# A change to a kernel

A Trainium2 kernel in Tile. Each change is traced through the code before it is run; then its result is given, and at the end why.

## The inputs

From the reference program:

~~~python
D_MODEL = 2048
BATCH = 1
SEQ = 256
DEPTH = 1
MEM_LEN = 256
RMS_EPS = 1e-6
MLSTM_HEADS = 4
MLSTM_WIDTH = D_MODEL // 2
MLSTM_V_DIM = MLSTM_WIDTH // MLSTM_HEADS
MLSTM_QK_DIM = MLSTM_V_DIM // 2
MLSTM_QK_WIDTH = MLSTM_HEADS * MLSTM_QK_DIM
MLSTM_CHUNK = 64
GATE_SOFTCAP = 15.0
RWKV_WIDTH = D_MODEL // 2
RWKV_HEAD = 64
RWKV_HEADS = RWKV_WIDTH // RWKV_HEAD
RWKV_DECAY_RANK = 64
RWKV_A_RANK = 64
RWKV_GATE_RANK = 160
RWKV_GN_EPS = 64e-5
MLSTM_COLS = (MLSTM_QK_WIDTH, MLSTM_QK_WIDTH, MLSTM_WIDTH, MLSTM_WIDTH, MLSTM_HEADS, MLSTM_HEADS)
RWKV_COLS = (RWKV_WIDTH, RWKV_WIDTH, RWKV_WIDTH, RWKV_DECAY_RANK, RWKV_A_RANK, RWKV_GATE_RANK)
MLSTM_TOTAL = sum(MLSTM_COLS)
RWKV_TOTAL = sum(RWKV_COLS)
GATE_TOTAL = 2 * D_MODEL
IN_COLS = MLSTM_TOTAL + RWKV_TOTAL + GATE_TOTAL
XATTN_HEADS = 4
XATTN_HEAD_DIM = 128
XATTN_WIDTH = XATTN_HEADS * XATTN_HEAD_DIM
D_FF = 4 * D_MODEL
CONV_WIDTH = 3
kernel_name = "hybrid_mlstm_rwkv7_gated_xattn_convffn"
~~~

The reference program's inputs, by name, type and shape:

~~~text
x: float32 [1, 256, 2048]
mem: float32 [1, 256, 2048]
mix_pre_norm: float32 [1, 2048]
w_in: float32 [1, 2048, 10536]
mlstm_b_i: float32 [1, 4]
mlstm_b_f: float32 [1, 4]
mlstm_head_norm: float32 [1, 1024]
rwkv_mu: float32 [1, 3360]
rwkv_w0: float32 [1, 1024]
rwkv_w_up: float32 [1, 64, 1024]
rwkv_a0: float32 [1, 1024]
rwkv_a_up: float32 [1, 64, 1024]
rwkv_g_up: float32 [1, 160, 1024]
rwkv_k_k: float32 [1, 1024]
rwkv_k_a: float32 [1, 1024]
rwkv_r_k: float32 [1, 16, 64]
rwkv_ln_g: float32 [1, 1024]
rwkv_ln_b: float32 [1, 1024]
w_branch_a: float32 [1, 1024, 2048]
w_branch_b: float32 [1, 1024, 2048]
w_mix_out: float32 [1, 2048, 2048]
mix_post_norm: float32 [1, 2048]
xattn_pre_norm: float32 [1, 2048]
mem_norm: float32 [1, 2048]
xattn_wq: float32 [1, 2048, 512]
xattn_wkv: float32 [1, 2048, 1024]
xattn_wo: float32 [1, 512, 2048]
xattn_post_norm: float32 [1, 2048]
ffn_pre_norm: float32 [1, 2048]
ffn_w_up: float32 [1, 2048, 16384]
ffn_conv_w: float32 [1, 3, 16384]
ffn_conv_b: float32 [1, 16384]
ffn_w_down: float32 [1, 8192, 2048]
ffn_post_norm: float32 [1, 2048]
~~~

## The kernel

This version passes the check below. Parts that the changes do not touch are left out, as marked.

~~~python
import math
from contextlib import ExitStack
import numpy as np
import concourse.bass as bass
import concourse.tile as tile
from concourse import mybir
F32 = mybir.dt.float32
F32R = mybir.dt.float32r
AF = mybir.ActivationFunctionType
ALU = mybir.AluOpType
AX = mybir.AxisListType
P = 128
D = 2048
S = 256
KD = D // P
EPS = 1e-6
GN_EPS = 64e-5
# ... lines 18 to 40 left out
        self.eng, self.fixed, self.per, self.spent = eng, fixed, per, 0.0
# ... lines 42 to 52 left out
class Spread:
# ... lines 54 to 56 left out
        self.bulk, self.back, self.chains = [], [], []
# ... lines 58 to 71 left out
    def add(self, gen, chain=0, phase=0, back=False, ahead_of=None):
        s = {"gen": gen, "done": False, "gap": chain, "next": self.tick + phase}
        if ahead_of in self.back:
            self.back.insert(self.back.index(ahead_of), s)
        else:
            (self.chains if chain else self.back if back else self.bulk).append(s)
        return s
# ... lines 79 to 96 left out
        for _ in range(n):
# ... lines 98 to 101 left out
    def need(self, s):
        while s and not s["done"]:
            if s in self.bulk:
                self._piece(self.bulk[0])
            elif s in self.back:
                self._piece(self.back[0])
            else:
                self._piece(s)
# ... lines 110 to 113 left out
def _layer(ctx, tc, nc, d, dbg):
    act, dve = Meter(nc.scalar, 200.0, 0.83), Meter(nc.vector, 70.0, 1.04)
    pool, pe, sp = nc.gpsimd, nc.tensor, nc.sync
    side = Spread(act, dve)
    cp = ctx.enter_context(tc.tile_pool(name="cp", bufs=1))
# ... lines 119 to 121 left out
    def U(name, shape=None, dt=F32):
        return mp.tile(shape or [P, 8, S], dt, tag="U", bufs=7, name=name)
    def T2(name, shape=None, dt=F32):
        return mp.tile(shape or [P, 2, S], dt, tag="T2", bufs=6, name=name)
# ... lines 126 to 129 left out
    def C(name, tag, shape=None, dt=F32):
        return mp.tile(shape or [P, S], dt, tag=tag, bufs=1, name=name)
    def small(name, shape, bufs=2):
        return mp.tile(shape, F32, tag="sm_" + name, bufs=bufs, name=name)
    def acc(name, shape=None):
        return pp.tile(shape or [P, 512], F32, tag="acc", bufs=4, name=name)
    def aux(name, shape=None):
        return pp.tile(shape or [P, 512], F32, tag="aux", bufs=4, name=name)
    def mm(out, lhsT, rhs, start=True, stop=True):
        pe.matmul(out, lhsT, rhs, start=start, stop=stop, skip_group_check=True)
    def keep_warm(n):
        q = aux("warm", [P, P])
        for _ in range(n):
# ... lines 143 to 150 left out
    def pcol(n, i=0, w=1):
        return par[:, PC[n] + i:PC[n] + i + w]
    def ccol(n, w, o=0):
        return con[:, CC[n] + o:CC[n] + o + w]
    ident = ccol("id", 128)
    E2 = [slice(0, 64), slice(64, 128)]
# ... lines 157 to 174 left out
    def rstd_of(out, ss, n, eps=EPS):
        v = small("var", [P, 8])[:, 0:out.shape[1]]
        dve.tensor_scalar(v, ss, 1.0 / n, eps, op0=ALU.mult, op1=ALU.add)
        pool.tensor_tensor(out, v, mhalf[:, 0:out.shape[1]], op=ALU.pow)
# ... lines 179 to 184 left out
    def split_gain(hi, lo, src, g):
        act.activation(hi, src, AF.Identity, scale=g)
        dve.scalar_tensor_tensor(lo, src, g, hi, op0=ALU.mult, op1=ALU.subtract)
    def bc(ap, n):
        return ap.unsqueeze(1).broadcast_to((ap.shape[0], n, ap.shape[1]))
    class Stat:
# ... lines 191 to 199 left out
        def add(self, src):
            if self.n == 0:
                self.start()
                act.activation(self.acc, src, AF.Square)
            else:
                q = self.square()
                act.activation(q, src, AF.Square)
                dve.tensor_add(self.acc, self.acc, q)
            self.n += 1
        def fold(self):
            dve.tensor_add(self.acc[:, 0], self.acc[:, 0], self.acc[:, 1])
        def last(self, src, tag, meanwhile):
            self.fold()
            sq = C("sql", tag, [P, 2, S])
# ... lines 214 to 249 left out
    def block(kind, srcs, xs, evac, before=None, cols=512, pool_=None, pre=None, bankwise=False, tail=0):
        blocks.append(dict(kind=kind, srcs=srcs, xs=xs, evac=evac, before=before, cols=cols,
                           pool=pool_ or acc, pre=pre, task=None, bankwise=bankwise, tail=tail))
# ... lines 253 to 473 left out
    M, tasks = {}, {}
# ... lines 475 to 509 left out
    def sm_rest(wa, gl0, gl1):
# ... lines 511 to 520 left out
        for i, (name, bias) in enumerate((("lw", "w0"), ("at", "a0"))):
            o = M[name] = U(name)
            for p4 in range(2):
                qs = [aux("zwa", [P, 2, S]) for _ in range(2)]
# ... lines 525 to 544 left out
    def gates():
# ... lines 546 to 605 left out
        for _ in range(4):
# ... lines 607 to 615 left out
        pw = U("pw", [P, 4, 384])
# ... lines 617 to 619 left out
        for _ in range(4):
            yield
        for h2 in range(2):
# ... lines 623 to 627 left out
            for j in range(2):
                h = h2 * 2 + j
                for (jt, dq), ci in CI.items():
                    o = jt * 256 + dq * 64 - jt * 128
                    dve.tensor_scalar(pw[:, h, o:o + 64], q[:, j, dq * 64:(dq + 1) * 64], cols[:, ci, h:h + 1], 0.0,
                                      op0=ALU.subtract, op1=ALU.max)
                yield
        for h in range(4):
            act.activation(pw[:, h], pw[:, h], AF.Exp, scale=-1.0)
        for o in (0, 256):
            for e in range(2):
                v = pw[E2[e], :, o + e * 64:o + e * 64 + 64]
                pool.tensor_mul(v, v, bc(ccol("im", 64)[E2[e]], 4))
            pool.memset(pw[E2[1], :, o:o + 64], 0.0)
        yield
    pce = cp.tile([P, 8, 4], F32, name="pce")
    def r_evac(hf):
        def gen(ps):
            if hf == 0:
                M["rr"] = U("rr")
            for g in range(2):
                pr = PR()
                dve.tensor_mul(pr, ps[g], bc(st0.rb, 2))
# ... lines 651 to 656 left out
    def k_evac(hf):
        def gen(ps):
            if hf == 0:
                M["KR"] = big("KR", [P, 8, 4, 2, 64])
                M["BK"] = big("BK", [P, 8, 4, 2, 64])
            kr = M["BK"].rearrange("p a c s t -> p a (c s t)")
            for g in range(2):
                pr = PR()
                dve.tensor_mul(pr, ps[g], bc(st0.rb, 2))
# ... lines 666 to 670 left out
            for g in range(2):
                tasks["k"] = side.add(k_group(hf * 4 + g * 2), back=True)
            if hf == 1:
                tasks["inv"] = side.add(inverses(), back=True)
        return gen
    def k_group(p0):
        yield from side.patience(tasks["smr"], 60)
        KR, BK, at, lw, rr = M["KR"], M["BK"], M["at"], M["lw"], M["rr"]
        ss = slice(p0, p0 + 2)
        yield from side.patience(tasks["gates"], 60)
        if p0 == 0:
            tables("natural_log_exp_and_others")
        if p0 % 4:
            kt = U("kt", [P, 4, 2, S])
            k2, kk, nr, ep = (kt[:, i] for i in range(4))
        else:
            kt = [C("kt", f"au{i}", [P, 2, 2, S]) for i in range(2)]
            k2, kk, nr, ep = (kt[i // 2][:, i % 2] for i in range(4))
        kr = BK.rearrange("p a c s t -> p a (c s t)")[:, ss, 0:S]
        f8 = lambda v: v.rearrange("p a (c t) -> p (a c) t", c=4)
        KR8, BK8 = (v[:, ss].rearrange("p a c s t -> p (a c) s t") for v in (KR, BK))
        cum = lw[:, ss]
        for j in range(2):
            dve.tensor_tensor_scan(cum[:, j], seg, cum[:, j], 0.0, op0=ALU.mult, op1=ALU.add)
        for j in range(2):
            act.activation(kk[:, j], kr[:, j], AF.Identity, scale=pcol("kk", p0 + j))
        act.activation(nr, kk, AF.Square)
        q = yield from head_sums("ssk", nr)
        dve.tensor_scalar(nr, q, 1e-24, None, op0=ALU.max)
        act.activation(ep, cum, AF.Exp, scale=DECAY)
        yield
        act.activation(nr, nr, AF.Ln)
        act.activation(nr, nr, AF.Exp, scale=-0.5)
        yield
        for j in range(2):
            act.activation(k2[:, j], at[:, p0 + j], AF.Identity, scale=pcol("ka", p0 + j), bias=oka[:, p0 + j:p0 + j + 1])
        dve.tensor_mul(kk, kk, nr)
        pool.tensor_mul(KR8[:, :, 1], f8(rr[:, ss]), f8(ep))
        dve.scalar_tensor_tensor(KR8[:, :, 0, 1:64], f8(kk)[:, :, 1:64], -1.0, f8(ep)[:, :, 0:63],
                                 op0=ALU.mult, op1=ALU.mult)
        pool.tensor_scalar(KR8[:, :, 0, 0], f8(kk)[:, :, 0], -1.0, None, op0=ALU.mult)
        pool.tensor_copy(pce[:, ss], ep.rearrange("p a (c t) -> p a c t", c=4)[:, :, :, 63])
        pool.tensor_mul(k2, kr, k2)
        yield
        act.activation(nr, cum, AF.Exp, scale=-DECAY)
        dve.tensor_mul(kk, kk, at[:, ss])
        yield
        for e in range(2):
            dve.tensor_mul(BK8[E2[e], :, e], f8(kk)[E2[e]], f8(nr)[E2[e]])
            pool.tensor_mul(BK8[E2[e], :, 1 - e], f8(k2)[E2[e]], f8(nr)[E2[e]])
        yield
        for j in range(2):
            dve.scalar_tensor_tensor(rr[:, p0 + j], rr[:, p0 + j], pcol("rk", p0 + j), k2[:, j], op0=ALU.mult, op1=ALU.mult)
        yield
    def head_sums(name, v):
        h, l = T2("hsh", dt=F32R), T2("hsl", dt=F32R)
        yield
        split(h, l, v)
        for _ in range(3):
            yield
        q = aux(name, [P, 2, S])
        for j in range(2):
            mm(q[:, j], bones, h[:, j], stop=False)
            mm(q[:, j], bones, l[:, j], start=False)
        return q
    def inverses():
        yield from side.patience(tasks["k"], 60)
        KR, BK = M["KR"], M["BK"]
        flat = lambda v: v.rearrange("p a b -> p (a b)")
        L = C("L", "au0", [P, 32, 32])
        pool.memset(L, 0.0)
        pool.memset(flat(L)[:, 0:1024:33], 1.0)
        comp = C("comp", "bg0", [P, 32, 32])
        for hc in range(4):
            hf, c0 = hc // 2, hc % 2 * 2
            q = aux("gramA", [P, 2, 4, 64])
            for ci in range(2):
                for j in range(4):
                    for e in range(2):
                        p = hf * 4 + j
                        mm(q[E2[e], ci, j], KR[E2[e], p, c0 + ci, 0], BK[E2[e], p, c0 + ci, e])
            o = comp[:, :, hc * 8:hc * 8 + 8].rearrange("p s u -> p u s")
            v = q.rearrange("p a j s -> p (a j) s")
            dve.tensor_scalar(o, v[:, :, 0:32], ccol("bd", 1), None, op0=ALU.mult)
            dve.scalar_tensor_tensor(o, v[:, :, 32:64], ccol("bd", 1, 32), o, op0=ALU.mult, op1=ALU.add)
            yield
        A = C("A", "au1", [P, 32, 32])
        dve.transpose(flat(A), flat(comp))
        yield
        tmp = C("tmp", "bg0", [P, 1024])
        for j in range(31):
            n = j + 1, 31 - j
            o = tmp[:, 0:n[0] * n[1]].rearrange("p (r i) -> p r i", r=n[0])
            dve.tensor_tensor(o, L[:, 0:j + 1, j].unsqueeze(2).broadcast_to((P,) + n),
                              A[:, j, j + 1:32].unsqueeze(1).broadcast_to((P,) + n), op=ALU.mult)
            dve.tensor_add(L[:, 0:j + 1, j + 1:32], L[:, 0:j + 1, j + 1:32], o)
            if j % 2:
                yield
        M["cmt"] = U("cmt", [P, 2, 32, 32])
        dve.transpose(flat(M["cmt"][:, 0]), flat(L))
        Lt = C("Lt", "au1", [P, 32, 32])
        act.copy(Lt, L.rearrange("p c i -> p i c"))
        yield
        dve.transpose(flat(M["cmt"][:, 1]), flat(Lt))
        M["inv"] = True
# ... lines 776 to 784 stand in the diff
                M["vT"], M["vt"] = U("vT"), U("vt", [P, 2, 1024])
            for g in range(2):
                p0 = hf * 4 + g * 2
                pr = PR()
                dve.tensor_mul(pr, ps[g], bc(st0.rb, 2))
                yield
                for j in range(2):
                    shiftmix(M["vT"][:, p0 + j], pr[:, j], 16 + p0 + j)
                yield
            for _ in range(4):
                yield
            for t in range(2):
                q = aux("vt", [P, 4, 128])
                for j in range(4):
                    pe.transpose(q[:, j], M["vT"][:, hf * 4 + j, t * P:(t + 1) * P], ident)
                act.copy(M["vt"][:, t, hf * 512:(hf + 1) * 512], q)
                yield
            M["v", hf] = True
            start_rwkv()
            tasks["bon", hf] = side.add(bonus(hf), back=True, ahead_of=tasks["inv"])
        return gen
    def bonus(hf):
        yield from side.patience(tasks["k"], 60)
        M["bv"] = M["vT"]
        for g in range(2):
            p0 = hf * 4 + g * 2
            q = yield from head_sums("bon", M["rr"][:, p0:p0 + 2])
# ... lines 812 to 944 stand in the diff
                yield from side.patience(tasks["k"], 12)
                M["qk"] = U("qk")
            qk = M["qk"]
            for g in range(2):
                o = qk[:, i * 4 + g * 2:i * 4 + g * 2 + 2]
                if i == 0:
                    dve.tensor_mul(o, ps[g], bc(st0.rb, 2))
                else:
                    dve.scalar_tensor_tensor(o, ps[g], 128 ** -0.5, bc(st0.rb, 2), op0=ALU.mult, op1=ALU.mult)
# ... lines 954 to 965 stand in the diff
        def gen(ps):
            if n == 0:
                M["vm"] = U("vm", [P, 2, 1024])
            for t in range(2):
                act.activation(M["vm"][:, t, n * 512:(n + 1) * 512], ps[t], AF.Copy, scale=st0.rc[:, t:t + 1])
            yield
        return gen
    def o_evac(n):
        def gen(ps):
            if n == 0:
                side.need(tasks["bon", 1])
                M["so"] = U("so", [P, 2, 1024])
            for t in range(2):
                act.activation(M["so"][:, t, n * 512:(n + 1) * 512], ps[t], AF.Sigmoid, scale=st0.rc[:, t:t + 1])
            yield
            if n == 1:
                yield from mlstm()
        return gen
    def mlstm():
        pw, vm, so = M["pw"], M["vm"], M["so"]
        M["pws"] = T2("pws")
        pool.tensor_add(M["pws"].rearrange("p a b -> p (a b)").rearrange("p (h q) -> p h q", h=4),
                        pw[:, :, 128:256], pw[:, :, 256:384])
        for t in range(2):
            js = [0] if t == 0 else [0, 1]
            qd = aux("den", [P, 4])
            pws = pw[:, :, 0:128]
            if t:
# ... lines 994 to 1044 stand in the diff
        split(gs[:, 0], gs[:, 1], gl0)
        act.copy(g3[0:32], gl1[0:32])
        dve.tensor_sub(g3[32:64], gl1[0:32], g3[0:32])
        act.copy(g3[64:96], gl1[0:32])
        yield
        yield
        for p2 in range(4):
            if p2 % 2 == 0:
                w = gup[p2 // 2]
                wh, wl = C("gwh", "bg0", [P, 2, 512], F32R), C("gwl", "bg1", [P, 512], F32R)
                split(wh[:, 0], wl, w[:, 0])
                act.copy(wh[0:32, 1], w[0:32, 1])
                dve.tensor_sub(wh[64:96, 1], w[0:32, 1], wh[0:32, 1])
                act.copy(wh[32:64, 1], w[0:32, 1])
                for _ in range(4):
                    yield
            s2 = slice(p2 * 2, p2 * 2 + 2)
            q = aux("zg", [P, 2, S])
            for j in range(2):
                c = slice(p2 % 2 * 256 + j * P, p2 % 2 * 256 + j * P + P)
                mm(q[:, j], wh[:, 0, c], gs[:, 0], stop=False)
# ... lines 1066 to 1072 stand in the diff
        def gen(ps):
            sg = [T2("sg") for _ in range(2)]
            M["sg", i, cb] = sg
            for g in range(2):
                dve.tensor_mul(sg[g], ps[g], bc(st0.rb, 2))
                act.activation(sg[g], sg[g], AF.Sigmoid)
                yield
        return gen
    def br_evac(i, cb):
        def gen(ps):
            sg = M["sg", i, cb]
            if cb == 0 and i == 0:
                M["pa"] = [U("pa0"), U("pa1")]
            if cb == 0 and i == 1:
                M["mg"] = [big("mgh", dt=F32R), big("mgl", dt=F32R)]
            for g in range(2):
                s2 = slice(cb * 4 + g * 2, cb * 4 + g * 2 + 2)
# ... lines 1090 to 1092 left out
                else:
                    dve.tensor_mul(sg[g], ps[g], sg[g])
                    dve.tensor_add(sg[g], sg[g], pa)
                    split(M["mg"][0][:, s2], M["mg"][1][:, s2], sg[g])
                yield
        return gen
    def y_evac(b, st, key, gname):
        def gen(ps):
            if b == 0:
                M[key] = [U("z0"), U("z1")]
            z = M[key][b // 2]
            last = [ps[1][:, 0], xo3["apart"]] if b == 3 and key == "z2" else []
            def carry(g, js=(0, 1)):
                for j in js:
                    m = (b % 2) * 4 + g * 2 + j
                    act.activation(z[:, m], last[j] if g and last else ps[g][:, j], AF.Copy, scale=pcol(gname, b * 4 + g * 2 + j))
# ... lines 1109 to 1120 left out
            if b == 3:
                yield from st.column_of_sums()
        return gen
    def part(v, k2):
        return v[k2 // 4][:, (k2 % 4) * 2:(k2 % 4) * 2 + 2]
    class Residual:
        def __init__(self, st, key, st2, hi, lo, gname, early):
# ... lines 1128 to 1130 left out
            self.task = side.add(self.run(), chain=2 if early else 0)
        def run(self):
            st, key, hi, lo, gname = self.a
            z, xr = M[key], M["xr"]
            for _ in range(10):
# ... lines 1136 to 1145 left out
            def parts(i, js=(0, 1)):
                for j in js:
                    k = i * 2 + j
                    act.activation(hi[:, k], part(xr, i)[:, j], AF.Identity, scale=pcol(gname, k))
                for j in js:
                    k = i * 2 + j
                    dve.scalar_tensor_tensor(lo[:, k], part(xr, i)[:, j], pcol(gname, k), hi[:, k],
                                             op0=ALU.mult, op1=ALU.subtract)
                self.ready = i + 1
            def scale(i):
                dve.tensor_mul(part(z, i), part(z, i), bc(rb, 2))
            def add(i):
                dve.tensor_add(part(xr, i), part(xr, i), part(z, i))
# ... lines 1159 to 1164 left out
            if self.early:
                scale(1)
                parts(0)
            else:
                parts(0)
                scale(1)
            yield
            for i in range(1, 8):
                if i == 1:
                    add(1)
                if i < 7:
                    scale(i + 1)
                    add(i + 1)
                parts(i)
                if i == 1 and not self.early:
                    side.more()
                if self.early:
                    self.st2.add(part(xr, i - 1))
                elif i == 6:
                    self.stats = side.add(self.squares(), chain=1)
                yield
            if self.early:
                self.st2.add(part(xr, 7))
                self.stats = side.add(self.st2.column_of_sums(1), chain=1)
        def squares(self):
# ... lines 1190 to 1192 left out
            for _ in range(2):
                yield
            yield from self.st2.finish(2)
        def wait(self, n):
            for _ in range(n):
# ... lines 1198 to 1200 left out
            side.need(self.task)
            side.need(self.stats)
# ... lines 1203 to 1207 left out
    for hf in range(2):
        block("fm", W("w_in", hf), xs0, r_evac(hf), pre=pre_r0 if hf == 0 else None)
    for hf in range(2):
        block("fm", W("w_in", 2 + hf), xs0, k_evac(hf))
    for hf in range(2):
        block("fm", W("w_in", 4 + hf), xs0, v_evac(hf))
    def drain_bulk():
        while side.bulk:
            side._piece(side.bulk[0])
    block("fm", W("w_in", 6), xs0, q_evac(0))
    block("fm", W("w_in", 7), xs0, q_evac(1), )
    for n in range(2):
        block("tm", W("w_in", 8 + n), xs0, vm_evac(n))
# ... lines 1221 to 1228 stand in the diff
    def mem_prep():
        M["mh"], M["ml"] = hT("mh"), hT("ml")
        ts = []
        for c in range(10):
            if c % 2 == 0 and c < 8:
                ts.append(C("mem", f"bg{c // 2 % 2}", [P, 4, S]))
                sp.dma_start(ts[c // 2], d["mem"][:, c * 2:c * 2 + 4])
            if c >= 2:
                t = ts[c // 2 - 1][:, c % 2 * 2:c % 2 * 2 + 2]
                for j in range(2):
                    k = c * 2 - 4 + j
                    split_gain(M["mh"][:, k], M["ml"][:, k], t[:, j], pcol("mg", k))
                stm.add(t)
            yield
        yield from stm.finish()
    def start_mem():
        tasks["mem"] = side.add(mem_prep(), chain=3)
    def gated(i, cb, before):
        xs = lambda k: (M[("ha", "hb")[i]][0][:, k], M[("ha", "hb")[i]][1][:, k])
        return block("fm", W("w_br", i * 4 + cb), xs, br_evac(i, cb), before=before)
    AHEAD = 2
    for i in range(2):
        for cb in range(4 + AHEAD):
            if cb >= AHEAD:
                before = None
                if cb == AHEAD:
                    before = need_hb if i else lambda: side.need(o1["task"])
# ... lines 1256 to 1259 left out
    def load_x():
        M["xr"] = [U("xr0"), U("xr1")]
        for i in range(2):
            sp.dma_start(M["xr"][i], d["x"][:, i * 8:i * 8 + 8])
    def mo_xs(k):
        if k == 12:
            side.need(br["task"])
# ... lines 1267 to 1272 left out
    def start_res1():
        side.need(tasks["mem"])
# ... lines 1275 to 1277 left out
    def kx_evac(ps):
        M["kT"] = [T2("kT") for _ in range(2)]
        for g in range(2):
            dve.tensor_mul(M["kT"][g], ps[g], bc(stm.rb, 2))
        yield
    def qx_evac(ps):
        M["qT"] = [T2("qT") for _ in range(2)]
        for g in range(2):
            act.copy(M["qT"][g], ps[g])
        tasks["sm"] = side.add(stagger([softmax(h) for h in range(4)]), chain=1)
        yield
    def vx_evac(ps):
        xv = C("xv", "bg0", [P, 2, 512])
        M["xv"] = [xv[:, t] for t in range(2)]
        for g in range(2):
            for t in range(2):
                act.activation(M["xv"][t][:, g * S:(g + 1) * S], ps[g][:, t], AF.Copy, scale=stm.rc[:, t:t + 1])
        yield
    def stagger(gens):
        live, left = [], list(gens)
        live.append(left.pop(0))
        next(live[0])
        yield
        yield from M["res"].wait(4)
        while live or left:
            if left:
                live.append(left.pop(0))
# ... lines 1305 to 1310 left out
    def softmax(h):
        qT, kT = M["qT"], M["kT"]
        q = aux("xsc", [P, 2, S])
        for t in range(2):
            mm(q[:, t], qT[h // 2][:, h % 2, t * P:(t + 1) * P], kT[h // 2][:, h % 2])
        mx = small("mx", [P, 2], bufs=4)
        dve.tensor_reduce(mx, q, axis=AX.X, op=ALU.max)
        yield
        if h == 0:
            yield from M["res"].wait(4)
            M["spr"] = C("spr", "bg1", [P, 2, 2, S])
            M["sx"] = small("sx", [P, 2, 2], bufs=1)
            for i, sc in enumerate((128 ** -0.5, -128 ** -0.5)):
                dve.tensor_scalar(M["sx"][:, i], stx.rc, sc, None, op0=ALU.mult)
# ... lines 1325 to 1327 left out
        ps_ = small("psum", [P, 2])
        for t in range(2):
            act.activation(pr[:, t], q[:, t], AF.Exp, scale=sx[:, 0, t:t + 1], bias=mx[:, t:t + 1], accum_out=ps_[:, t:t + 1])
        dve.reciprocal(ps_, ps_)
        for t in range(2):
            dve.tensor_scalar(pr[:, t], pr[:, t], ps_[:, t:t + 1], None, op0=ALU.mult)
        yield
        q = aux("xpT", [P, 2, S])
        for t in range(2):
            for mt in range(2):
                pe.transpose(q[:, mt, t * P:(t + 1) * P], pr[:, t, mt * P:(mt + 1) * P], ident)
        if h % 2 == 0:
            M["pTs", h // 2] = C("pT", f"au{h // 2}", [P, 2, 2, S])
        M["pT", h] = M["pTs", h // 2][:, h % 2]
        act.copy(M["pT", h], q)
        yield
    def xo():
        M["oT"] = U("oT", [P, 2, 4, S], F32R)
        for h2 in range(2):
            q = aux("xo", [P, 2, S])
            for j in range(2):
                h = h2 * 2 + j
                for mt in range(2):
                    mm(q[:, j], M["xv"][mt][:, h * P:(h + 1) * P], M["pT", h][:, mt], start=(mt == 0), stop=(mt == 1))
            split(M["oT"][:, 0, h2 * 2:h2 * 2 + 2], M["oT"][:, 1, h2 * 2:h2 * 2 + 2], q)
# ... lines 1353 to 1357 left out
    def need_o():
        side.need(tasks["sm"])
        side.need(xv["task"])
        side.need(side.add(xo()))
# ... lines 1362 to 1365 left out
    def start_ffn():
        M["cv"] = C("cv", "ysb0", [P, 4, P])
        act.dma_start(M["cv"], d["conv"])
        side.need(xo3["task"])
# ... lines 1370 to 1376 left out
    def fu_evac(b):
        def gen(ps):
            us = [C("us", f"bg{g}", [P, 2, S]) for g in range(2)]
            tt = [[C("tg", f"m{j}") for j in range(2)], [C("tu", f"mt{j}") for j in range(2)]]
# ... lines 1381 to 1393 left out
            if b == 0:
                yield from M["res"].wait(30)
# ... lines 1396 to 1449 left out
    def x_tokens():
        M["xt"] = []
        for f in range(4):
            if f % 2 == 0:
                M["xt"].append(U("xt", [P, 2, 1024]))
            for t in range(2):
                q = aux("xt", [P, 4, P])
                for j in range(4):
                    k = f * 4 + j
                    pe.transpose(q[:, j], M["xr"][k // 8][:, k % 8, t * P:(t + 1) * P], ident)
                act.copy(M["xt"][f // 2][:, t, f % 2 * 512:f % 2 * 512 + 512], q.rearrange("p a b -> p (a b)"))
                yield
    def load_gain():
        M["gain"] = mp.tile([P, D], F32, tag="hT", bufs=2, name="gain")
        sp.dma_start(M["gain"], d["fpg"].partition_broadcast(P))
    def fd_evac(n):
        def gen(ps):
            if n:
                z = mp.tile([P, 2, 1024], F32, tag="hT", bufs=2, name="z3")
            else:
                z = U("z3", [P, 2, 1024])
            M["z3", n] = z
            if n == 0:
                M["ssq"], M["rco"] = small("ssq", [P, 2, 4], bufs=1), small("rco", [P, 2], bufs=1)
            ssq, rco = M["ssq"], M["rco"]
            def squares(g):
                jk = T2("jk", [P, 512])
                act.activation(jk, ps[g], AF.Square, accum_out=ssq[:, g // 2, n * 2 + g % 2:n * 2 + g % 2 + 1])
            def gain(g):
                c = slice(g % 2 * 512, g % 2 * 512 + 512)
                dve.tensor_mul(z[:, g // 2, c], ps[g], M["gain"][:, n * 1024 + c.start:n * 1024 + c.stop])
            def finish(t):
                ss = small("sso", [P, 1], bufs=2)
                dve.tensor_reduce(ss, ssq[:, t], axis=AX.X, op=ALU.add)
                rstd_of(rco[:, t:t + 1], ss, D)
            def result(t, c):
                f = slice(c % 2 * 512, c % 2 * 512 + 512)
                x, z_ = M["xt"][c // 2][:, t, f], M["z3", c // 2][:, t, f]
                if t and c == 1:
                    act.activation(z_, z_, AF.Copy, scale=rco[:, t:t + 1])
                    pool.tensor_add(x, x, z_)
                else:
                    dve.scalar_tensor_tensor(x, z_, rco[:, t:t + 1], x, op0=ALU.mult, op1=ALU.add)
                (act if t and c != 1 else sp).dma_start(d["out"][t, :, c * 512:c * 512 + 512], x)
# ... lines 1494 to 1517 left out
    for n in range(2):
        block("tm", W("w_fd", n), ax(n), fd_evac(n), cols=1024, pool_=acc if n else aux,
# ... lines 1520 to 1526 left out
def _ptile(v):
    return np.ascontiguousarray(v.reshape(-1, P).T)
def constants():
# ... lines 1530 to 1533 left out
    con[:, CC["sm"]:CC["sm"] + 64] = (i % 64)[:, None] < j[None]
    con[:, CC["im"]:CC["im"] + 64] = (i % 64)[:, None] <= j[None]
    con[:, CC["bd"]:CC["bd"] + 64] = (i % 64)[:, None] // 32 == j[None] // 32
    return con
def prepare(i):
# ... lines 1539 to 1553 left out
    put("hn", _ptile(f["mlstm_head_norm"][0]))
# ... lines 1555 to 1561 left out
    put("lng", _ptile(f["rwkv_ln_g"][0]))
    put("lnb", _ptile(f["rwkv_ln_b"][0]))
# ... lines 1564 to 1575 left out
    o["a_up"] = f["rwkv_a_up"][0]
    o["g_up"] = f["rwkv_g_up"][0]
    o["w_br"] = np.concatenate([_blocks(f["w_branch_a"][0], 512), _blocks(f["w_branch_b"][0], 512)], 0)
    o["w_mo"] = _blocks(f["w_mix_out"][0], 512)
    kv = f["xattn_wkv"][0]
    o["w_xk"], o["w_xv"] = _blocks(kv[:, :512], 512), _blocks(kv[:, 512:], 512)
    o["w_xq"] = _blocks(f["xattn_wq"][0], 512)
    o["w_xo"] = _blocks(f["xattn_wo"][0], 512)
    fu = f["ffn_w_up"][0].reshape(D, 2, 32, 256).transpose(0, 2, 1, 3).reshape(D, 2 * DFF)
    o["w_fu"] = _blocks(fu, 512)
    o["w_fd"] = _blocks(f["ffn_w_down"][0], 1024)
    return o
def kernel(**inputs):
# ... lines 1589 to 1595 stand in the diff
    with tile.TileContext(nc) as tc:
        layer(tc, d)
    r = run_bass_kernel_spmd(nc, [arrays], core_ids=[0])
    return np.asarray(r.results[0]["out_0_dram"]).reshape(1, S, D)
~~~

## The check

Each version is built for the chip and then run in the instruction-level simulator with its race detector on. The run must end, and the outputs must be finite and agree with the reference within bounds. A version can fail by a data race, a semaphore race, a deadlock, NaN or inf, wrong values, a read of memory that it has not written, or a refusal by the build. The simulator fills memory that was never written with NaN and refuses most reads of bytes that still belong to an earlier tile. Tile gives a tile its slot at its first write; tiles of one tag take their slots in the order in which the code first writes them, while other ready work may be reordered; a deadlock over slots is found when the kernel is built. The race detector takes semaphore waits and drains, with what follows from them, as order. Queue order serves between TensorE's matmuls and transposes, except in the row-tile case below; on another engine it does not order a compute instruction's write after an earlier compute instruction's read, whatever the distance. It also counts as data races, when nothing orders them, two engines on one PSUM bank and 32-partition quadrant, reads included; two matmuls from different row tiles of one tiling mode into one bank and quadrant; and two Pool instructions in which different Q7 cores both read or both write the same 16 partitions, the cores being counted from each operand's start partition. A wait on an engine's compute instruction covers its earlier compute instructions. Most reads of SBUF or PSUM bytes last written under another tensor's name are refused, padding included.

## Change 1, to the kernel above

~~~diff
--- before.py
+++ after.py
@@ -776,9 +776,8 @@
         start_rwkv()
         yield
     def start_rwkv():
-        for hf in range(2):
-            if M.get("inv") and ("v", hf) in M and hf not in tasks:
-                tasks[hf] = side.add(rwkv(hf), chain=3, phase=4 + hf)
+        if M.get("inv") and ("v", 0) in M and ("v", 1) in M and "r" not in tasks:
+            tasks["r"] = side.add(rwkv(), chain=GAP, phase=4)
     def v_evac(hf):
         def gen(ps):
             if hf == 0:
@@ -812,133 +811,197 @@
             dve.tensor_mul(M["bv"][:, p0:p0 + 2], q, M["vT"][:, p0:p0 + 2])
             yield
     T = [cp.tile([P, 4, 64], F32, name=f"T{hf}") for hf in range(2)]
-    def rwkv(hf):
-        KR, BK = M["KR"], M["BK"]
+    GAP = 3
+    def rwkv():
+        KR, BK, vt, cmt = M["KR"], M["BK"], M["vt"], M["cmt"]
         sm, im = ccol("sm", 64), ccol("im", 64)
-        p0 = hf * 4
         flat = lambda ap: ap.rearrange("p a t -> p (a t)")
         bd = bc(ccol("bd", 64), 4).rearrange("p j (b s) -> p j b s", b=2)
-        def heads():
+        H = range(2)
+        heads = [(hf, j, e) for hf in H for j in range(4) for e in H]
+        bg = [C("bg", f"bg{hf}", [P, 2, 512]) for hf in H]
+        bkt = [bg[hf][:, 0].rearrange("p (j t) -> p j t", j=4) for hf in H]
+        gx = [C("gx", f"gx{hf}", [P, 512]) for hf in H]
+        gr = [[v.rearrange("p (e j t) -> p e j t", e=2, j=4) for v in (bg[hf][:, 1], gx[hf])] for hf in H]
+        au = [C("au", f"au{hf}", [P, 2, 2, 4, 64]) for hf in H]
+        ab, uv = [v[:, 0] for v in au], [v[:, 1] for v in au]
+        m = [C("m", f"m{hf}", [P, 2, 4, 32]) for hf in H]
+        mt = [C("mt", f"mt{hf}", [P, 4, 64]) for hf in H]
+        ysb = [None, None]
+        def gram(c, hf):
+            qs = [aux("gram", [P, 4, 128]) for _ in H]
             for j in range(4):
-                for e in range(2):
-                    yield j, e
-        ysb = None
+                for e in H:
+                    mm(qs[e][:, j], flat(BK[E2[e], hf * 4 + j, c]), flat(KR[E2[e], hf * 4 + j, c]))
+            def evac():
+                for e in H:
+                    dve.tensor_mul(ab[hf][:, e], qs[e][:, :, 0:64], bc(sm, 4))
+                    dve.tensor_mul(gr[hf][c % 2][:, e], qs[e][:, :, 64:128], bc(im, 4))
+            return evac
+        def turn(q, c, hf, js):
+            for j in js:
+                pe.transpose(q[:, j - js[0]], flat(BK[:, hf * 4 + j, c]), ident)
+        def inverse(c, hf, k):
+            return cmt[:, k, :, hf * 16 + c * 4:hf * 16 + c * 4 + 4].rearrange("p s j -> p j s")
+        def diagonal(c):
+            for hf in H:
+                dve.tensor_scalar(m[hf][:, 0], inverse(c, hf, 0), ccol("bd", 1), None, op0=ALU.mult)
+        def transposed(c):
+            for hf in H:
+                dve.tensor_mul(mt[hf].rearrange("p j (b s) -> p j b s", b=2),
+                               inverse(c, hf, 1).unsqueeze(2).broadcast_to((P, 4, 2, 32)), bd)
+        def values(c):
+            for hf in H:
+                v = vt[E2[c % 2], c // 2, hf * 512:(hf + 1) * 512].rearrange("p (j e v) -> p e j v", j=4, e=2)
+                for e in H:
+                    act.copy(uv[hf][E2[1 - e], e], v[:, e])
+        def carried(c):
+            for hf in H:
+                for e in H:
+                    act.copy(ab[hf][E2[e], e], KR[E2[e], hf * 4:hf * 4 + 4, c, 0])
+                    act.copy(uv[hf][E2[e], e], T[hf][E2[e]])
+        def quarter(name, c, js, more):
+            q = aux(name, [P, 512])
+            if more:
+                turn(q[:, 256:512].rearrange("p (j t) -> p j t", j=2), c, 1, js)
+            return q, q[:, 0:256].rearrange("p (h j s) -> p h j s", h=2, j=4)
+        def level1(q, v, more):
+            for hf, j, e in heads:
+                mm(v[E2[e], hf, j], ab[hf][E2[e], e, j], m[hf][E2[e], 0, j])
+            def evac():
+                for hf in H:
+                    act.copy(m[hf][:, 1], v[:, hf])
+                if more:
+                    act.copy(flat(bkt[1][:, 0:2]), q[:, 256:512])
+            return evac
+        evs = [gram(0, hf) for hf in H]
+        for ev in evs:
+            ev()
+        yield
+        diagonal(0)
+        transposed(0)
+        values(0)
+        yield
+        level1(*quarter("lv1", 0, (0, 1), True), True)()
+        yield
         for c in range(4):
+            more = c < 3
             if c % 2 == 0:
-                ysb = C(f"ysb{hf}", f"ysb{hf}", [P, 8, 64])
-            bg = C("bg", f"bg{hf}", [P, 2, 512])
-            bkt = bg[:, 0].rearrange("p (j t) -> p j t", j=4)
-            gr = bg[:, 1].rearrange("p (e j t) -> p e j t", e=2, j=4)
-            if c < 3:
-                q = aux("bkt", [P, 4, 128])
-                for j in range(4):
-                    pe.transpose(q[:, j], flat(BK[:, p0 + j, c]), ident)
-                act.copy(bkt, q)
-            au = C("au", f"au{hf}", [P, 2, 2, 4, 64])
-            ab, uv = au[:, 0], au[:, 1]
-            qs = [aux("gram", [P, 4, 128]) for _ in range(2)]
-            for j, e in heads():
-                mm(qs[e][:, j], flat(BK[E2[e], p0 + j, c]), flat(KR[E2[e], p0 + j, c]))
-            for e in range(2):
-                dve.tensor_mul(ab[:, e], qs[e][:, :, 0:64], bc(sm, 4))
-                dve.tensor_mul(gr[:, e], qs[e][:, :, 64:128], bc(im, 4))
-                yield
-            m, mt = C("m", f"m{hf}", [P, 2, 4, 32]), C("mt", f"mt{hf}", [P, 4, 64])
-            m, t1 = m[:, 0], m[:, 1]
-            inv = [M["cmt"][:, k, :, hf * 16 + c * 4:hf * 16 + c * 4 + 4].rearrange("p s j -> p j s") for k in range(2)]
-            dve.tensor_scalar(m, inv[0], ccol("bd", 1), None, op0=ALU.mult)
-            dve.tensor_mul(mt.rearrange("p j (b s) -> p j b s", b=2), inv[1].unsqueeze(2).broadcast_to((P, 4, 2, 32)), bd)
-            v = M["vt"][E2[c % 2], c // 2, hf * 512:(hf + 1) * 512].rearrange("p (j e v) -> p e j v", j=4, e=2)
-            for e in range(2):
-                act.copy(uv[E2[1 - e], e], v[:, e])
-            yield
-            q = aux("lv1", [P, 4, 32])
-            for j, e in heads():
-                mm(q[E2[e], j], ab[E2[e], e, j], m[E2[e], j])
-            act.copy(t1, q)
-            q = aux("X", [P, 4, 64])
-            for j, e in heads():
-                mm(q[E2[e], j], ab[E2[1 - e], e, j], uv[E2[1 - e], e, j])
-            for e in range(2):
-                act.copy(uv[E2[e], e], q[E2[e]])
+                ysb = [C(f"ysb{hf}", f"ysb{hf}", [P, 8, 64]) for hf in H]
+            q, v = quarter("lv2", c, (2, 3), more)
+            x = aux("X", [P, 2, 4, 64])
+            for hf, j, e in heads:
+                r = slice(0, P) if c else E2[1 - e]
+                mm(x[E2[e], hf, j], ab[hf][r, e, j], uv[hf][r, e, j])
+            ev = []
+            if more:
+                ev.append(gram(c + 1, 0))
+            for hf, j, e in heads:
+                mm(v[e * 64:e * 64 + 32, hf, j], m[hf][E2[e], 1, j], mt[hf][E2[e], j, 32:64])
+            for hf in H:
+                for e in H:
+                    r = slice(e * 64, e * 64 + 32)
+                    dve.tensor_copy(mt[hf][r, :, 32:64], v[r, hf])
+                    act.copy(uv[hf][E2[e], e], x[E2[e], hf])
+            if more:
+                act.copy(flat(bkt[1][:, 2:4]), q[:, 256:512])
+            for f in ev:
+                f()
+            yield
+            if more:
+                diagonal(c + 1)
+            yield
+            if c == 2:
+                yield from turned(0, ysb_done)
+                yield
+            q = aux("U", [P, 2, 4, 64])
+            ev = []
+            if more:
+                qb = aux("bkt", [P, 4, 128])
+                turn(qb, c, 0, (0, 1, 2, 3))
+                ev.append(gram(c + 1, 1))
+            for hf, j, e in heads:
+                mm(q[E2[e], hf, j], mt[hf][E2[e], j], uv[hf][E2[e], e, j])
+            for hf in H:
+                act.copy(uv[hf][E2[0], 0], q[E2[0], hf])
+                dve.tensor_copy(uv[hf][E2[1], 1], q[E2[1], hf])
+            if more:
+                act.copy(bkt[0], qb)
+            for f in ev:
+                f()
+            yield
+            if more:
+                transposed(c + 1)
+            yield
+            if more:
+                lv1 = quarter("lv1", c + 1, (0, 1), c + 1 < 3)
+                q = aux("Tn", [P, 2, 4, 64])
+                for hf, j, e in heads:
+                    mm(q[E2[e], hf, j], bkt[hf][:, j, e * 64:e * 64 + 64], uv[hf][:, e, j])
+            qy = aux("Y", [P, 2, 4, 64])
+            for hf, j, e in heads:
+                mm(qy[E2[e], hf, j], gr[hf][c % 2][:, e, j], uv[hf][:, e, j], start=(hf == 0 and j == 0), stop=(c == 0))
             if c:
-                q = aux("X0", [P, 4, 64])
-                for j, e in heads():
-                    mm(q[E2[e], j], KR[E2[e], p0 + j, c, 0], T[hf][E2[e], j])
-                for e in range(2):
-                    dve.tensor_add(uv[E2[e], e], uv[E2[e], e], q[E2[e]])
-            yield
-            q = aux("lv2", [P, 4, 32])
-            for j, e in heads():
-                mm(q[e * 64:e * 64 + 32, j], t1[E2[e], j], mt[E2[e], j, 32:64])
-            for e in range(2):
-                r = slice(e * 64, e * 64 + 32)
-                dve.tensor_copy(mt[r, :, 32:64], q[r])
-            yield
-            q = aux("U", [P, 4, 64])
-            for j, e in heads():
-                mm(q[E2[e], j], mt[E2[e], j], uv[E2[e], e, j])
-            act.copy(uv[E2[0], 0], q[E2[0]])
-            dve.tensor_copy(uv[E2[1], 1], q[E2[1]])
-            yield
-            if c < 3:
-                q2 = aux("Tn", [P, 4, 64])
-                for j, e in heads():
-                    mm(q2[E2[e], j], bkt[:, j, e * 64:e * 64 + 64], uv[:, e, j])
+                for hf, j, e in heads:
+                    mm(qy[E2[e], hf, j], KR[E2[e], hf * 4 + j, c, 1], T[hf][E2[e], j], start=False)
+            f = level1(*lv1, c + 1 < 3) if more else None
+            if more:
+                for hf in H:
+                    pcb = pce[:, hf * 4:hf * 4 + 4, c].unsqueeze(2).broadcast_to((P, 4, 64))
+                    if c:
+                        dve.tensor_add(T[hf], T[hf], q[:, hf])
+                        dve.tensor_mul(T[hf], T[hf], pcb)
+                    else:
+                        dve.tensor_mul(T[hf], q[:, hf], pcb)
             cr = E2[c % 2]
-            ye = ysb.rearrange("p (a b) v -> p b a v", b=2)
-            qy = [aux("Y", [P, 4, 64]) for _ in range(2)]
-            for j, e in heads():
-                mm(qy[e][cr, j], gr[:, e, j], uv[:, e, j], start=(j == 0), stop=(c == 0))
-            if c:
-                for j, e in heads():
-                    mm(qy[e][cr, j], KR[E2[e], p0 + j, c, 1], T[hf][E2[e], j], start=False)
-            for e in range(2):
-                act.copy(ye[cr, e], qy[e][cr])
-            if c < 3:
-                pcb = pce[:, p0:p0 + 4, c].unsqueeze(2).broadcast_to((P, 4, 64))
-                if c:
-                    dve.tensor_add(T[hf], T[hf], q2)
-                    dve.tensor_mul(T[hf], T[hf], pcb)
-                else:
-                    dve.tensor_mul(T[hf], q2, pcb)
-            yield
-            if c % 2 == 0:
-                continue
-            if c == 1:
-                side.need(tasks["bon", hf])
-                bv = M["bv"]
-            tt = c // 2
-            y = ysb
+            for hf in H:
+                ye = ysb[hf].rearrange("p (a b) v -> p b a v", b=2)
+                for e in H:
+                    act.copy(ye[cr, e], qy[E2[e], hf])
+            if f:
+                f()
+            yield
+            if more:
+                values(c + 1)
+                yield
+                carried(c + 1)
+            yield
+            if c % 2:
+                ysb_done = ysb
+                yield from norm(ysb, [gr[hf][1].rearrange("p e j t -> p (e j) t") for hf in H])
+        yield from turned(1, ysb)
+        tasks["hb"] = side.add(hb_split(), back=True)
+    def norm(ysb, sqs):
+        for hf, y in enumerate(ysb):
             mean = small("gm", [P, 8])
             dve.tensor_reduce(mean, y, axis=AX.X, op=ALU.add)
             dve.tensor_scalar(mean, mean, -1.0 / 64, None, op0=ALU.mult)
             dve.tensor_add(y, y, mean.unsqueeze(2).broadcast_to((P, 8, 64)))
-            yield
-            bg = C("bg", f"bg{hf}", [P, 2, 512])
-            sq = bg[:, 0].rearrange("p (a b) -> p a b", a=8)
-            act.activation(sq, y, AF.Square)
+            act.activation(sqs[hf], y, AF.Square)
+            yield
+        rs = []
+        for hf in range(2):
             var = small("gv", [P, 8])
-            dve.tensor_reduce(var, sq, axis=AX.X, op=ALU.add)
-            r = small("gr", [P, 8])
-            rstd_of(r, var, 64, GN_EPS)
-            yield
-            dve.tensor_mul(y, y, r.unsqueeze(2).broadcast_to((P, 8, 64)))
-            yield
-            yield
-            q = aux("yT", [P, 4, 128])
+            dve.tensor_reduce(var, sqs[hf], axis=AX.X, op=ALU.add)
+            rs.append(small("gr", [P, 8]))
+            rstd_of(rs[hf], var, 64, GN_EPS)
+        yield
+        for hf, y in enumerate(ysb):
+            dve.tensor_mul(y, y, rs[hf].unsqueeze(2).broadcast_to((P, 8, 64)))
+        yield
+    def turned(tt, ysb):
+        for hf in range(2):
+            side.need(tasks["bon", hf])
+        qs = [aux("yT", [P, 4, 128]) for _ in range(2)]
+        for hf, y in enumerate(ysb):
             for j in range(4):
-                pe.transpose(q[:, j], y[:, j * 2:j * 2 + 2].rearrange("p a b -> p (a b)"), ident)
-            z = bg[:, 1].rearrange("p (j t) -> p j t", j=4)
+                pe.transpose(qs[hf][:, j], y[:, j * 2:j * 2 + 2].rearrange("p a b -> p (a b)"), ident)
+        for hf in range(2):
             for j in range(4):
-                act.activation(z[:, j], q[:, j], AF.Identity, scale=pcol("lng", p0 + j), bias=pcol("lnb", p0 + j))
-            yield
-            bvs = bv[:, p0:p0 + 4, tt * P:(tt + 1) * P]
-            dve.tensor_add(bvs, bvs, z)
-            yield
-        M["r", hf] = True
-        if ("r", 1 - hf) in M:
-            tasks["hb"] = side.add(hb_split(), back=True)
+                p = hf * 4 + j
+                o = M["bv"][:, p, tt * P:(tt + 1) * P]
+                dve.scalar_tensor_tensor(o, qs[hf][:, j], pcol("lng", p), o, op0=ALU.mult, op1=ALU.add)
+        yield
     def q_evac(i):
         def gen(ps):
             if i == 0:
@@ -954,12 +1017,14 @@
                 yield
             if i == 1:
                 side.need(tasks["gates"])
-                for h in range(4):
-                    q = aux("sc", [P, 384])
-                    for jt in range(2):
-                        mm(q[:, jt * 256:jt * 256 + 256 - jt * 128], qk[:, 4 + h, jt * 128:(jt + 1) * 128],
-                           qk[:, h, jt * 128:256])
-                    dve.tensor_mul(M["pw"][:, h], M["pw"][:, h], q)
+                for h2 in range(2):
+                    qs = [aux("sc", [P, 384]) for _ in range(2)]
+                    for h in (h2 * 2, h2 * 2 + 1):
+                        for jt in range(2):
+                            mm(qs[h % 2][:, jt * 256:jt * 256 + 256 - jt * 128], qk[:, 4 + h, jt * 128:(jt + 1) * 128],
+                               qk[:, h, jt * 128:256])
+                    for h in (h2 * 2, h2 * 2 + 1):
+                        dve.tensor_mul(M["pw"][:, h], M["pw"][:, h], qs[h % 2])
                     yield
         return gen
     def vm_evac(n):
@@ -994,51 +1059,50 @@
                 pws = M["pws"].rearrange("p a b -> p (a b)").rearrange("p (h q) -> p h q", h=4)
             for h in range(4):
                 mm(qd[:, h:h + 1], pws[:, h], ones)
+            qn = [aux("num", [P, 2, 256]) for _ in range(2)]
+            for h in range(4):
+                for i, jt in enumerate(js):
+                    o = jt * 256 + t * 128 - jt * 128
+                    mm(qn[h // 2][:, h % 2], pw[:, h, o:o + 128], vm[:, jt, h * 256:(h + 1) * 256],
+                       start=(i == 0), stop=(i == len(js) - 1))
             rd = small("rd", [P, 4])
             act.activation(rd, qd, AF.Abs)
             dve.tensor_max(rd, rd, enm[:, t])
             dve.reciprocal(rd, rd)
-            yield
-            for h2 in range(2):
-                q = aux("num", [P, 2, 256])
-                for j in range(2):
-                    h = h2 * 2 + j
-                    for i, jt in enumerate(js):
-                        o = jt * 256 + t * 128 - jt * 128
-                        mm(q[:, j], pw[:, h, o:o + 128], vm[:, jt, h * 256:(h + 1) * 256],
-                           start=(i == 0), stop=(i == len(js) - 1))
-                ssh = small("ssh", [P, 2])
-                jk = T2("jk")
-                for j in range(2):
-                    h = h2 * 2 + j
-                    act.activation(jk[:, j], q[:, j], AF.Square, scale=rd[:, h:h + 1], accum_out=ssh[:, j:j + 1])
-                r = small("rh", [P, 2])
-                rstd_of(r, ssh, 256)
-                dve.tensor_mul(r, r, rd[:, h2 * 2:h2 * 2 + 2])
-                for j in range(2):
-                    h = h2 * 2 + j
-                    o = so[:, t, h * 256:(h + 1) * 256]
-                    dve.scalar_tensor_tensor(o, q[:, j], r[:, j:j + 1], o, op0=ALU.mult, op1=ALU.mult)
+            ssh = small("ssh", [P, 4])
+            for h in range(4):
+                if h % 2 == 0:
+                    jk = T2("jk")
+                act.activation(jk[:, h % 2], qn[h // 2][:, h % 2], AF.Square, scale=rd[:, h:h + 1],
+                               accum_out=ssh[:, h:h + 1])
+            r = small("rh", [P, 4])
+            rstd_of(r, ssh, 256)
+            dve.tensor_mul(r, r, rd)
+            for h in range(4):
+                o = so[:, t, h * 256:(h + 1) * 256]
+                dve.scalar_tensor_tensor(o, qn[h // 2][:, h % 2], r[:, h:h + 1], o, op0=ALU.mult, op1=ALU.mult)
+            for _ in range(4):
                 yield
         ha = [U(f"ha{i}", dt=F32R) for i in range(2)]
         M["ha"] = ha
-        for k2 in range(4):
-            q = aux("haT", [P, 2, S])
-            for j in range(2):
-                k = k2 * 2 + j
+        for k4 in range(2):
+            qs = [aux("haT", [P, 2, S]) for _ in range(2)]
+            for j in range(4):
                 for t in range(2):
-                    pe.transpose(q[:, j, t * P:(t + 1) * P], so[:, t, k * P:(k + 1) * P], ident)
-            for j in range(2):
-                k = k2 * 2 + j
-                split_gain(ha[0][:, k], ha[1][:, k], q[:, j], pcol("hn", k))
+                    k = k4 * 4 + j
+                    pe.transpose(qs[j // 2][:, j % 2, t * P:(t + 1) * P], so[:, t, k * P:(k + 1) * P], ident)
+            for j in range(4):
+                k = k4 * 4 + j
+                split_gain(ha[0][:, k], ha[1][:, k], qs[j // 2][:, j % 2], pcol("hn", k))
+            yield
             yield
     def hb_split():
         side.need(o1["task"])
         gl0, gl1 = M["gl"]
         gup = [C("gup", f"au{i}", [P, 2, 512]) for i in range(2)]
         for i, w in enumerate(gup):
-            pool.dma_start(w[:, 0], d["g_up"][0:128, i * 512:i * 512 + 512])
-            pool.dma_start(w[0:32, 1], d["g_up"][128:160, i * 512:i * 512 + 512])
+            sp.dma_start(w[:, 0], d["g_up"][0:128, i * 512:i * 512 + 512])
+            sp.dma_start(w[0:32, 1], d["g_up"][128:160, i * 512:i * 512 + 512])
         hb = [U(f"hb{i}", dt=F32R) for i in range(2)]
         M["hb"] = hb
         gs, g3 = T2("gs", dt=F32R), C("g3", "m0", dt=F32R)
@@ -1066,7 +1130,9 @@
                 mm(q[:, j], wh[:, 0, c], gs[:, 1], start=False, stop=False)
                 mm(q[:, j], wl[:, c], gs[:, 0], start=False, stop=False)
                 mm(q[:, j], wh[0:96, 1, c], g3[0:96], start=False)
-            dve.tensor_mul(M["bv"][:, s2], M["bv"][:, s2], q)
+            for j in range(2):
+                p = p2 * 2 + j
+                dve.scalar_tensor_tensor(M["bv"][:, p], M["bv"][:, p], pcol("lnb", p), q[:, j], op0=ALU.add, op1=ALU.mult)
             split(hb[0][:, s2], hb[1][:, s2], M["bv"][:, s2])
             yield
     def gate_evac(i, cb):
@@ -1221,8 +1287,7 @@
     for n in range(2):
         o1 = block("tm", W("w_in", 10 + n), xs0, o_evac(n))
     def need_hb():
-        for hf in range(2):
-            side.need(tasks[hf])
+        side.need(tasks["r"])
         side.need(tasks["hb"])
     sty = Stat("sty")
     stm = Stat("stm", "ysb0")
@@ -1589,7 +1654,7 @@
     import concourse.bacc as bacc
     from concourse.bass_utils import run_bass_kernel_spmd
     arrays = {f"in_{k}_dram": np.ascontiguousarray(v) for k, v in prepare(inputs).items()}
-    nc = bacc.Bacc("TRN2", target_bir_lowering=False, num_devices=1, dynamic_dma_scratch_size=8192)
+    nc = bacc.Bacc("TRN2", target_bir_lowering=False, num_devices=1, dynamic_dma_scratch_size=4096)
     d = {k[3:-5]: nc.dram_tensor(k, v.shape, mybir.dt.from_np(v.dtype), kind="ExternalInput").ap()
          for k, v in arrays.items()}
     d["out"] = nc.dram_tensor("out_0_dram", (2, P, D), F32, kind="ExternalOutput").ap()
~~~

### Trace

1. The hunks in order.
 - `start_rwkv`: one task `"r"`, chain `GAP`, waiting for `inv` and both `v` halves.
 - `rwkv`: both halves fused. Tags bg, au, m and mt are allocated once; tags `gx0` and `gx1` are new. Aux tiles are lv1, lv2, X, U, Tn, Y, bkt and gram. `norm` and `turned` are split out.
 - `q_evac`: sc in pairs.
 - `mlstm`: den plus two num banks; `ssh` and `rh` become [P,4]; haT in pairs.
 - `hb_split`: loads move to `sp`, and `lnb` is applied here.
 - `need_hb`: waits for `tasks["r"]`.
 - DMA scratch goes from 8192 to 4096.

2. Space. `gx0` and `gx1` are [P,512] F32, so 2 × 2048 = 4096 bytes per partition are added, and the scratch gives back 8192 − 4096 = 4096. `ssh` and `rh` grow from 8 to 16 bytes, which stays inside the 32-byte padding. bg, au, m and mt keep their shapes. The net is zero. The Pool-queue loads in `hb_split` are now `sp.dma_start`, which uses no Pool ring. Whether omitted lines issue other Pool DMAs is not visible.

3. Names and scope. `GAP` is assigned after `start_rwkv` is defined, but that function is called from generators (`inverses`, `v_evac`), and `T` is likewise late-bound. `ysb_done` is set at c=1 and read at c=2. `lv1` exists exactly when `more` holds. `f` is a closure or None at `if f`. The nested `evac` functions capture their own arguments, not the loop's `q`.

4. Prologue. `gram(0, hf)` uses 2+2 aux banks and fills ab and gr[hf][0]. Next come `diagonal(0)`, `transposed(0)` and `values(0)`. `level1` reads ab rows E2[e] and m[:,0], and evacuates m[:,1] on all 128 partitions. The lv1 bank also holds transposes of BK for hf 1, j 0 and 1, in columns 256 to 511, copied to bkt[1][:,0:2]. Every product in that bank is a single start matmul. A later `first_mm` clears bits, not data, so the transposes and the lv1 values both survive.

5. Is anything unwritten read at c=0? X takes rows `E2[1 - e]`, which hold v in uv and are written by `values(0)`. uv[E2[e],e] is written from x before U reads it. lv2 writes partitions e*64 to e*64+31, and `dve.tensor_copy(mt[hf][r, :, 32:64], v[r, hf])` reads only those. bkt[1][:,2:4] comes from the lv2 bank and bkt[0] from qb, both before Tn. At c=0 T is created by `dve.tensor_mul(T[hf], q[:, hf], pcb)` and first read by `carried(1)`.

6. Middle trip, c=1: who overwrites ab early? `level1` for chunk 1 is emitted in trip 0, and only then does `carried(1)` put KR into ab[E2[e],e] and T into uv[E2[e],e]. X then contracts 128 rows, v part plus T part, which is the old X plus X0. `gram(2, 0)` evacuates ab[0] after X has read it, and `gram(2, 1)` does so in the U stage. `values(2)` follows the Tn and Y reads of uv. m[:,0] is rewritten after trip 0's level1, and mt by `transposed` after U. Each overwrite is on a named tile and is emitted after its readers, so Tile supplies the waits.

7. gr buffers. c=1 uses gx and c=2 uses bg[:,1]. `norm` after c=1 writes its squares into gr[1], which is gx, whose last reader Y(1) is already emitted. The next writer, `gram(3, ...)`, comes in trip 2, after norm has run to its end. At c=3 norm again follows Y(3). `sqs` views as [P,8,64], matching `y`.

8. ysb slots. At c=2 new ysb tiles are made while the old ones are unread by `turned(0, ysb_done)`. With one buffer, is that a cycle? The first write to the new tile is the Y copy late in trip 2; the turned transposes are emitted earlier in that trip and depend on nothing after them. The old slot can therefore be released first.

9. Y accumulation. All sixteen heads share one bank of 512 fp32. Only (hf 0, j 0) starts, once for e=0 on partitions 0–63 and once for e=1 on 64–127. Does the second start erase the first head's bits? The Trainium skill's PSUM page limits the clear to the quadrants written, so the two do not touch each other. Later heads find clear bits and overwrite; for c>0 `KR ... start=False` adds exactly once. The bits that decide this are quadrants 0–1 for e=0 and 2–3 for e=1.

10. Row tiles. gram keeps e in separate banks (K=64, M=128). In level1, lv2, U and the KR part of Y, rows E2[e] go to output quadrants of E2[e]. X at c=0 crosses over, but each output half still has one row tile. Where K=128 and K=64 meet in Y's bank the tiling modes differ, which is outside the stated race.

11. Aux counts. lv2, X and two gram make 4. U, bkt and two gram make 4. lv1, Tn and Y make 3. `turned` takes 2, and mlstm's den plus two num make 3. Each group is evacuated before the next yield, and no evacuation depends on a later tile, so 4 slots do not cycle. On the shared lv2 bank ACT reads the transposes and DVE reads v; that is one tensor, and Tile orders same-bank accesses of two engines.

12. Operands. `scalar_tensor_tensor` in `turned` has qs (PSUM) and o (SBUF); in `hb_split` it has bv (SBUF) and q (PSUM). One PSUM tensor input each is legal for VectorE. `act.copy(ye[cr, e], qy[E2[e], hf])` moves between partition halves, as `values` does, with [64,4,64] on both sides. In the changed lines Pool work stays full-width pow in `rstd_of`.

13. Values. Formerly bv + z·lng + lnb was multiplied by the gate; now z·lng is added in `turned` and (bv + lnb)·q is formed per p. `turned` runs for tt 0 and 1, hf 0 and 1, so all 256 tokens and 8 columns are covered once. `rh` uses `rstd_of` on four columns with 256, the same arithmetic.

14. Tasks. `turned` needs both `bon` tasks; `tasks["bon", 1]` is set right after `start_rwkv()` in the same piece of `v_evac(1)`, before `rwkv` reaches c=2. `hb_split` is added only when rwkv ends, so gup takes au and wh and wl take bg after their last rwkv readers. Both `sp` loads wait only on earlier work. `need_hb` drives `"r"` first, so `"hb"` exists when looked up. Whether omitted lines still read the removed `M["r", hf]` is not shown.

15. U slots. At the ha tiles vT, vt, cmt and so are live, while qk, pw and vm have had their last reads emitted, so two slots come free. hb0 and hb1 follow the end of rwkv, when vt and cmt are released. No order cycle appears.

16. No fault was found. The riskiest new access is Y's shared bank with a single start per half; it is closed by `start=(hf == 0 and j == 0)` together with the per-quadrant clear. Remaining doubt lies in space with no shown margin, omitted Pool DMAs and task order. The forecast is a pass.

Verdict before the run: it passes the check (chance of passing: 80 in 100).

### Result

The version passed the check. It also gave the right result on a Trainium2 chip.

## Why change 1 passed

A near version failed with a data race:

~~~text
PsumBankConflict: PSUM bank conflict (core 0): PE WRITE(X_4172) and the earlier PE WRITE(X_4172) both use PSUM bank 4, partitions 0-31, and nothing orders them: the earlier instruction is PE instruction #2639 and engine PE is only synchronized with PE instructions through #2537. PSUM collision: two Tensor Engine matmuls from different row tiles (stationary operands at SBUF partitions 64 and 0, tiling mode 64x64) write the same PSUM bank quadrant (partitions 0-63 and 0-63) without ordering. The PE array runs different row tiles of one tiling mode concurrently; on trn2 this is NRT error 1004 (PSUM_COLLISION) at 4 or more fp32 columns per matmul and silently wrong sums at 1-2 columns.
[cut]
~~~

From that version to this one (the hunks that bear on the fault; 4 others are left out):

~~~diff
--- before.py
+++ after.py
@@ -856,9 +856,15 @@
                 for e in H:
                     act.copy(uv[hf][E2[1 - e], e], v[:, e])
-        def level1(c, more):
-            q = aux("lv1", [P, 512])
-            v = q[:, 0:256].rearrange("p (h j s) -> p h j s", h=2, j=4)
+        def carried(c):
+            for hf in H:
+                for e in H:
+                    act.copy(ab[hf][E2[e], e], KR[E2[e], hf * 4:hf * 4 + 4, c, 0])
+                    act.copy(uv[hf][E2[e], e], T[hf][E2[e]])
+        def quarter(name, c, js, more):
+            q = aux(name, [P, 512])
             if more:
-                turn(q[:, 256:512].rearrange("p (j t) -> p j t", j=2), c, 1, (0, 1))
+                turn(q[:, 256:512].rearrange("p (j t) -> p j t", j=2), c, 1, js)
+            return q, q[:, 0:256].rearrange("p (h j s) -> p h j s", h=2, j=4)
+        def level1(q, v, more):
             for hf, j, e in heads:
                 mm(v[E2[e], hf, j], ab[hf][E2[e], e, j], m[hf][E2[e], 0, j])
@@ -883,19 +889,14 @@
             if c % 2 == 0:
                 ysb = [C(f"ysb{hf}", f"ysb{hf}", [P, 8, 64]) for hf in H]
-            q = aux("lv2", [P, 512])
-            v = q[:, 0:256].rearrange("p (h j s) -> p h j s", h=2, j=4)
+            q, v = quarter("lv2", c, (2, 3), more)
+            x = aux("X", [P, 2, 4, 64])
+            for hf, j, e in heads:
+                r = slice(0, P) if c else E2[1 - e]
+                mm(x[E2[e], hf, j], ab[hf][r, e, j], uv[hf][r, e, j])
             ev = []
             if more:
-                turn(q[:, 256:512].rearrange("p (j t) -> p j t", j=2), c, 1, (2, 3))
                 ev.append(gram(c + 1, 0))
             for hf, j, e in heads:
                 mm(v[e * 64:e * 64 + 32, hf, j], m[hf][E2[e], 1, j], mt[hf][E2[e], j, 32:64])
-            x = aux("X", [P, 2, 4, 64])
-            for hf, j, e in heads:
-                mm(x[E2[e], hf, j], ab[hf][E2[1 - e], e, j], uv[hf][E2[1 - e], e, j], start=(hf == 0 and j == 0),
-                   stop=(c == 0))
-            if c:
-                for hf, j, e in heads:
-                    mm(x[E2[e], hf, j], KR[E2[e], hf * 4 + j, c, 0], T[hf][E2[e], j], start=False)
             for hf in H:
                 for e in H:
@@ -962,4 +964,6 @@
             if more:
                 values(c + 1)
+                yield
+                carried(c + 1)
             yield
             if c % 2:
~~~

The weakest place is X, which must add the v part and the carried state part of each head. For c of 1 to 3 the kernel runs one matmul per head: `r = slice(0, P) if c else E2[1 - e]`. `carried(c + 1)` has first put KR into `ab[hf][E2[e], e]` and T into `uv[hf][E2[e], e]`, so all 128 rows contract at once and no second row tile writes that output. At c=0 only rows `E2[1 - e]` are used: each output half gets one row tile, row 64 for partitions 0-63 and row 0 for 64-127.

The near version ran `ab[hf][E2[1 - e], e, j]` and then `KR[E2[e], hf * 4 + j, c, 0]` with `start=False` into the same `x[E2[e], hf, j]`. For e=0 these start at partitions 64 and 0 and both write 0-63, as the message says: X_4172, bank 4, tiling mode 64x64. Only e=0 writes those partitions, so the pair is one of each kind; hf and j are not named.

The deciding rule is in the message and the PSUM page: TensorE queue order does not cover different row tiles of one tiling mode writing one bank quadrant. The starting kernel was protected by a separate bank, `aux("X0", [P, 4, 64])`, joined by `dve.tensor_add`.

The trace in hindsight. The forecast was right. Step 10 decided it, with "each output half still has one row tile" for X at c=0; for c from 1 the reason stands in step 6, "X then contracts 128 rows", though not tied there to row tiles. Step 16 ranked Y's shared bank as riskiest, while the near run failed at X.

Step 15 is false in its count: "so two slots come free". Of 7 U slots, vT, vt, cmt and so hold 4, so qk, pw and vm free 3; ha needs 2, and the conclusion stands.

Steps 2 and 14 rested on left-out lines for other Pool DMAs and readers of `M["r", hf]`. The pass settles space, slot and task-order doubts; the chip run gave the right result too.

To carry over. When two K=64 products are accumulated into one PSUM bank, compare the start partitions of their stationary operands for each output quadrant. Different row tiles of one tiling mode there need separate banks, one start partition for both stationary operands, one K=128 matmul over both halves, or a wait or an explicit drain between them.
